# A change to a kernel

A Trainium2 kernel in raw Bass. Each change is traced through the code before it is run; then its result is given, and at the end why.

## The inputs

From the reference program:

~~~python
D_MODEL = 1024
BATCH = 1
SEQ = 1024
DEPTH = 1
D_HEAD = 64
H_SB = 8
H_DSA = 8
H_IDX = 8
D_IDX = 32
SB_W = H_SB * D_HEAD
DSA_W = H_DSA * D_HEAD
IDX_QW = H_IDX * D_IDX
IN_COLS = 3 * SB_W + 3 * DSA_W + IDX_QW + D_IDX + H_IDX + 2 * D_MODEL
D_FF = 4 * D_MODEL
N_META = 16
BLOCK_Q = 128
K_SEL_MAX = 256
ROPE_THETA = 500000.0
RMS_EPS = 1e-6
kernel_name = "hybrid_stickbreak_dsa_gated"
_drawn_inputs = setup_inputs
def setup_inputs(seed: int = 0) -> dict:
    key = jax.random.key(seed)
    ks = jax.random.split(key, 16)
    nrm = lambda k, shape, scale: jax.random.normal(k, shape, jnp.float32) * scale
    return {
        "x": nrm(ks[0], (BATCH, SEQ, D_MODEL), 1.0),
        "meta_tokens": nrm(ks[1], (N_META, D_MODEL), 1.0),
        "w_in": nrm(ks[2], (DEPTH, D_MODEL, IN_COLS), D_MODEL ** -0.5),
        "b_gate": nrm(ks[3], (DEPTH, 2 * D_MODEL), 0.1),
        "w_branch_sb": nrm(ks[4], (DEPTH, SB_W, D_MODEL), SB_W ** -0.5),
        "w_branch_dsa": nrm(ks[5], (DEPTH, DSA_W, D_MODEL), DSA_W ** -0.5),
        "w_out": nrm(ks[6], (DEPTH, D_MODEL, D_MODEL), D_MODEL ** -0.5),
        "g_mix_pre": 1.0 + nrm(ks[7], (DEPTH, D_MODEL), 0.02),
        "g_mix_post": 1.0 + nrm(ks[8], (DEPTH, D_MODEL), 0.02),
        "w_mlp_in": nrm(ks[9], (DEPTH, D_MODEL, D_FF), D_MODEL ** -0.5),
        "w_mlp_out": nrm(ks[10], (DEPTH, D_FF, D_MODEL), D_FF ** -0.5),
        "g_mlp_pre": 1.0 + nrm(ks[11], (DEPTH, D_MODEL), 0.02),
        "g_mlp_post": 1.0 + nrm(ks[12], (DEPTH, D_MODEL), 0.02),
    }
def setup_inputs(seed=0):
    import zlib
    import numpy as np
    out = dict(_drawn_inputs(seed))
    spreads = {}
    factors = {'g_mix_post': 30.502, 'g_mlp_pre': 38.498, 'g_mlp_post': 63.238}
    for name, (base, spread) in spreads.items():
        noise = np.random.default_rng([zlib.crc32(name.encode()), seed]).standard_normal(out[name].shape)
        drawn = base * np.exp(spread * noise) if base else spread * noise
        out[name] = __import__('jax').numpy.asarray(drawn.astype(out[name].dtype))
    for name, factor in factors.items():
        out[name] = (out[name] * factor).astype(out[name].dtype)
    return out
~~~

## The kernel

This version passes the check below. Parts that the changes do not touch are left out, as marked.

~~~python
import itertools
from contextlib import ExitStack
import numpy as np
import concourse.bass as bass
from concourse import mybir
F32, F32R, BF16, I32 = mybir.dt.float32, mybir.dt.float32r, mybir.dt.bfloat16, mybir.dt.int32
ALU, ACT = mybir.AluOpType, mybir.ActivationFunctionType
ds = bass.ds
P = 128
D = 1024
SEQ = 1024
META = 16
T = META + SEQ
KT = D // P
H, DH = 8, 64
HI, DI = 8, 32
# ... lines 17 to 22 left out
HALF = 512
# ... lines 24 to 33 left out
UNITS = [("iA", 0), ("iB", 0), ("iC", 0), ("rq", 0), ("rk", 0)]
# ... lines 35 to 41 left out
THIRDS = [(0, 348), (348, 696), (696, T)]
HALVES = [(META, META + HALF), (META + HALF, T)]
CHUNK = [(u, c0, c1) for u, (kind, p) in enumerate(UNITS) for c0, c1 in (HALVES if kind in ("iB", "rq", "q", "nq", "g") else THIRDS)]
NC_ALL = len(CHUNK)
FIRST_CHUNK = [min(n for n in range(NC_ALL) if CHUNK[n][0] == u) for u in range(U_BRANCH)]
LAST_CHUNK = [max(n for n in range(NC_ALL) if CHUNK[n][0] == u) for u in range(U_BRANCH)]
NC_STEP = FIRST_CHUNK[U_STEP]
ROPE_NO = {n: k for k, n in enumerate(n for n in range(NC_ALL) if UNITS[CHUNK[n][0]][0] in ROPED)}
LO_NO = {n: k for k, n in enumerate(n for n in range(NC_ALL) if UNITS[CHUNK[n][0]][0] not in ("v", "g"))}
CPU = {"iA": LAST_CHUNK[0] + 1}
STORES = []
for n_ in range(NC_ALL):
    kind_ = UNITS[CHUNK[n_][0]][0]
    dmas_ = {"iA": 8, "iC": 4, "v": 1, "g": 1}.get(kind_, 2)
    STORES.append(dmas_ + (STORES[n_ - 2] if n_ >= 2 else 0))
def even_chunks(keys):
    n = -(-keys // HALF)
# ... lines 59 to 69 left out
def pair_of(j):
    t, g, i = JOBS[j]
    return 4 * g + next(n for n, p in enumerate(PAIRS) if i in p)
# ... lines 73 to 76 left out
def pieces(g):
    h, cuts = 8 * g, []
    for n, (start, halves) in enumerate(((5, 2), (7, 1), (9, 2), (11, 1))):
# ... lines 80 to 100 left out
TPN, TP_BANK = {}, []
def tp_take(key, j):
    ring = (4, 5, 6) if j < NJ // 2 + 2 else (4, 5, 6, 0)
    TPN[key] = len(TP_BANK)
    TP_BANK.append(min(ring, key=lambda b: max([n for n, x in enumerate(TP_BANK) if x == b], default=-1)))
# ... lines 106 to 119 left out
SB_NO = {n_: k_ for k_, n_ in enumerate(SB_GROUPS)}
# ... lines 121 to 123 left out
TP_PREV = [max([m_ for m_ in range(n_) if TP_BANK[m_] == b_], default=None) for n_, b_ in enumerate(TP_BANK)]
# ... lines 125 to 137 left out
cost_ = lambda n: 3 * (CHUNK[n][2] - CHUNK[n][1]) * 0.4435
# ... lines 139 to 153 left out
STARTS = [[CHUNK[n_][0] for part_ in parts_ for n_, k_ in part_ if k_ == 0 and FIRST_CHUNK[CHUNK[n_][0]] == n_] for parts_ in FILL]
END_STEP = {CHUNK[n_][0]: j_ for j_ in range(NJ + 5) for part_ in ENDS[j_] for n_ in part_}
# ... lines 156 to 168 left out
USE = {job_: k_ for k_, job_ in enumerate(FIRST)}
def raw_no(j, odd):
    return 4 * (j // 2) + 2 * odd + j % 2
COPY_NO = {job_: k_ for k_, job_ in enumerate(x_ for x_ in FIRST if x_[0] in (1, 6, 5))}
ADD_NO = {job_: k_ for k_, job_ in enumerate(x_ for x_ in FIRST if x_[0] in (2, 7, 3))}
SQUARES = []
for k_, (p_, j_) in enumerate(FIRST):
# ... lines 176 to 179 left out
SQ_NO = {job_: k_ for k_, job_ in enumerate(SQUARES)}
# ... lines 181 to 193 left out
O_W = 16512
O_END = 229312
O_CONST = O_W + 6 * 4096
O_XA = O_CONST + 4608
# ... lines 198 to 211 left out
assert O_OST + 2048 <= O_END
def build(nc, x, meta, w_units, b_gate, g_pre, g_post, g_mlp_pre, g_mlp_post, ident, strict, fill,
          rope_i, rope_d, out):
    with ExitStack() as ctx:
        def at(name, shape, dt, off):
            return nc.alloc_sbuf_tensor_at(name, shape, dt, offset=off)
        def sem(name):
            return ctx.enter_context(nc.semaphore(name))
        def psum(stack, name, shape):
            return stack.enter_context(nc.psum_tensor(name, shape, F32))
        def scratch(name, *shape):
            return nc.dram_tensor(name, shape, F32, kind="Internal").ap()
        q_d, k_d = [scratch(f"q_d{t}", 2, H * DH, SEQ) for t in range(2)], [scratch(f"k_d{t}", 2, H * DH, T) for t in range(2)]
        v_d, iq_d, ik_d = scratch("v_d", 2 * H * DH, T), scratch("iq_d", 2, HI * DI, SEQ), scratch("ik_d", 2, DI, T)
        def head_rows(d, half, g):
            if g < H:
                return d[SB][half, g * DH:(g + 1) * DH, :]
            return d[DS][half].rearrange("(d h) t -> h d t", h=H)[g - H]
        g_d, o_d = scratch("g_d", 2 * D, SEQ), scratch("o_d", H, 2 * DH, SEQ)
        h1_d = nc.dram_tensor("h1_d", (SEQ, D), F32, kind="Internal").ap()
        w_raw = at("w_raw", [P, 2, KT, P], F32, O_W)
        w_hi = at("w_hi", [P, 2, KT, P], F32R, O_W + 8192)
        w_lo = at("w_lo", [P, 2, KT, P], F32R, O_W + 16384)
        idf = at("idf", [P, P], F32, O_CONST)
        idb = at("idb", [P, P], BF16, O_CONST + 512)
        strict_b = at("strict_b", [P, P], BF16, O_CONST + 768)
        fill_f = at("fill_f", [P, P], F32, O_CONST + 1024)
        strict_f = at("strict_f", [P, P], F32, O_CONST + 1536)
        bg = at("bg", [P, 2 * KT], F32, O_CONST + 2048)
        small = at("small", [P, 512], F32, O_CONST + 2560)
        x_hi = at("x_hi", [P, KT, T], F32R, O_XA)
        x_lo = at("x_lo", [P, KT, T], F32R, O_XA + KT * T * 4)
# ... lines 244 to 250 stand in the diff
        def round_unit(act, v, s, use):
            act.wait_ge(raw_landed[s], (use + 1) * 16)
            act.copy(w_hi[:, s], w_raw[:, s]).then_inc(hi_done, 1)
        def rest_unit(pool, v, s):
            pool.wait_ge(hi_done, v + 1)
            pool.tensor_tensor(w_lo[:, s], w_raw[:, s], w_hi[:, s].bitcast(F32), ALU.subtract).then_inc(lo_done, 1)
        def unit_mm(pe, s, a_hi, a_lo, outs, kts=range(KT), a_of=lambda kt: kt, before=None):
            kts = list(kts)
            for kt in kts:
                if before:
                    before(kt)
                for n, (w, a) in enumerate(((w_hi, a_hi), (w_hi, a_lo), (w_lo, a_hi))):
                    for o, c0, c1 in outs:
                        mm = pe.matmul(o, w[:, s, kt, :], a[:, a_of(kt), c0:c1], start=(kt == kts[0] and n == 0),
                                       stop=(kt == kts[-1] and n == 2))
            return mm
        xs = at("xs", [P, NT, D], F32, O_SEL)
# ... lines 268 to 273 stand in the diff
            x_in = [sem(f"n_x{c}") for c in range(NT)]
            xn_done, t_done, h_done, l_done, cast_done = (sem("n_" + n) for n in ("xn", "t", "hi", "lo", "cast"))
            block = st.enter_context(nc.Block())
            def rows(c):
                return LAST if c == NT - 1 else P
            @block.sync
            def _(sp):
                def load_x(c):
                    if c == 0:
                        sp.dma_start(xs[0:META, 0], meta).then_inc(x_in[0], 16)
                        sp.dma_start(xs[META:P, 0], x[0:P - META, :]).then_inc(x_in[0], 16)
                    else:
                        sp.dma_start(xs[0:rows(c), c], x[c * P - META:c * P - META + rows(c), :]).then_inc(x_in[c], 16)
                load_x(0)
                sp.dma_start(g_bc[:], g_pre.broadcast_to([P, D])).then_inc(g_in, 16)
                load_x(1)
# ... lines 290 to 297 stand in the diff
            @block.scalar
            def _(act):
                act.activation(small[:, 30:31], nc.const_aps.tensor(1.0, (P, 1), F32), ACT.Sqrt)
                def first(c):
                    r, s = rows(c), c % 2
                    act.wait_ge(x_in[c], 32 if c == 0 else 16)
                    act.activation(junk1[0:r], xs[0:r, c], ACT.Square, accum_out=small[0:r, s:s + 1]).then_inc(sq_done, 1)
                    act.wait_ge(var_done, c + 1)
                    act.activation(small[0:r, 4 + s:5 + s], small[0:r, 2 + s:3 + s], ACT.Sqrt).then_inc(std_done, 1)
                def second(c):
                    r, s = rows(c), c % 2
                    act.wait_ge(t_done, c + 1)
                    act.copy(x_hi[:, :, c * P:c * P + r], tps[s][:, :, 0:r]).then_inc(h_done, 1)
                first(0)
# ... lines 312 to 319 stand in the diff
                dve.wait_ge(g_in, 16)
                def first(c):
                    r, s = rows(c), c % 2
                    dve.wait_ge(sq_done, c + 1)
                    dve.tensor_scalar(small[0:r, 2 + s:3 + s], small[0:r, s:s + 1], 1.0 / D, EPS, ALU.mult, ALU.add).then_inc(var_done, 1)
                    dve.wait_ge(std_done, c + 1)
                    dve.reciprocal(small[0:r, 6 + s:7 + s], small[0:r, 4 + s:5 + s]).then_inc(r_done, 1)
                    dve.wait_ge(r_done, c + 1)
                    dve.wait_ge(t_done, c - 1) if c >= 2 else None
                    dve.scalar_tensor_tensor(xn[0:r, s], xs[0:r, c], small[0:r, 6 + s:7 + s], g_bc[0:r], ALU.mult, ALU.mult).then_inc(xn_done, 1)
                def second(c):
                    r, s = rows(c), c % 2
                    cols = slice(c * P, c * P + r)
                    dve.wait_ge(h_done, c + 1)
                    dve.tensor_tensor(x_lo[:, :, cols], tps[s][:, :, 0:r], x_hi[:, :, cols].bitcast(F32), ALU.subtract).then_inc(l_done, 1)
                first(0)
                for c in range(1, NT):
                    first(c)
                    second(c - 1)
                second(NT - 1)
                dve.wait_ge(const_in, 48)
                dve.tensor_copy(strict_b[:], strict_f[:]).then_inc(cast_done, 1)
# ... lines 342 to 347 stand in the diff
                    pe.wait_ge(xn_done, c + 1)
                    if c >= 2:
                        pe.wait_ge(l_done, c - 1)
# ... lines 351 to 356 stand in the diff
                    rest_unit(pool, v, v)
        stage_hi = at("stage_hi", [P, 2, HALF], F32R, O_STAGE)
        stage_lo = at("stage_lo", [P, 2, HALF], F32R, O_STAGE + 4096)
        o_raw = [at(f"o_raw{s}", [P, SEQ], F32, O_STAGE + 4096 * s) for s in range(2)]
        q_st = [at(f"q_st{s}", [P, SEQ], F32R, O_QK + s * QK_SET) for s in range(2)]
        k_hi = [at(f"k_hi{s}", [P, T], F32R, O_QK + s * QK_SET + 4096) for s in range(2)]
        k_lo = [at(f"k_lo{s}", [P, T], F32R, O_QK + s * QK_SET + 4096 + 4 * T) for s in range(2)]
        v_raw = at("v_raw", [P, T // 2 + 8], F32, O_VRAW)
        v_hl = at("v_hl", [P, 2, NT, 2 * DH], F32R, O_V)
        a_buf = at("a_buf", [P, 3, T], F32, O_A)
        n_buf = at("n_buf", [P, 2, T + 1], F32, O_N)
        pt_hi = [at(f"pt_hi{n}", [P, (PT_A, PT_B)[n]], F32R, O_PT + 4 * PT_A * n) for n in range(2)]
        pt_lo = [at(f"pt_lo{n}", [P, (PT_A, PT_B)[n]], F32R, O_PT + 4 * (PT_A + PT_B) + 4 * PT_A * n) for n in range(2)]
        o_st = at("o_st", [P, 2, 2 * P], F32, O_OST)
        o_pair = [at(f"o_pair{p}", [P, SEQ], F32, O_XA + (KT + 4 + p) * SEQ * 4) for p in range(4)]
        r_wide = at("r_wide", [P, SEQ], F32, O_SEL)
        r_last = at("r_last", [P, SEQ], F32, O_STAGE + 4096)
        sc = at("sc", [P, STOT], F32, O_SC)
        sel_tmp = at("sel_tmp", [P, T], F32, O_SEL)
        o_hi = at("o_hi", [P, KT, SEQ], F32R, O_XA)
        o_lo = at("o_lo", [P, KT, SEQ], F32R, O_XA + KT * SEQ * 4)
        rp_cos = at("rp_cos", [P, T], F32, O_A)
        rp_sin = at("rp_sin", [P, T], F32, O_A + 4 * T)
        rp_t1 = at("rp_t1", [P, HALF], F32, O_A + 8 * T)
        rp_t2 = at("rp_t2", [P, HALF], F32, O_A + 8 * T + 2048)
        qi = [at(f"qi{h}", [P, SEQ], F32R, off) for h, off in enumerate(
            [O_N, O_N + 4096, O_V, O_V + 4096, O_PT + 4 * T + 8192] + [O_QK + QK_SET + 4096 * k for k in range(3)])]
        ki = at("ki", [P, T], F32R, O_PT)
        relu_b = at("relu_b", [P, 4, HALF], F32, O_PT + 4 * T)
        rp_swp = at("rp_swp", [P, HALF], F32, O_PT + 4 * T + 12288)
        w_t = at("w_t", [HI, SEQ], F32, O_SEL)
        w_tok = at("w_tok", [P, NB * HI], F32, O_PT + 4 * T + 14336)
        NS = NB - 1
        neg, sgn, thr_n = st_bits[:, 0:NS], st_bits[:, 7:14], st_bits[:, 14:21]
# ... lines 391 to 399 stand in the diff
            qi_in = [sem(f"f_qiin{h}") for h in range(HI)]
            s_ready, s_relu, s_acc, search_op = (sem("f_" + n) for n in ("sready", "srelu", "sacc", "search"))
            q_in, v_in = [sem("f_qin0"), sem("f_qin1")], sem("f_vin")
            n_one, z_tp = sem("f_none"), sem("f_ztp")
            z_ready, zs_used, zd_used = sem("f_z"), sem("f_zsused"), sem("f_zdused")
            scan_done, a_done, exp_done, recip = (sem("f_" + n) for n in ("scan", "a", "exp", "recip"))
            tp_ready, tp_hi, tp_free = sem("f_tp"), sem("f_tphi"), sem("f_tpfree")
            sb_hi, sb_lo = sem("f_sbhi"), sem("f_sblo")
            pv_done, o_free, r_spread = sem("f_pv"), sem("f_ofree"), sem("f_rspread")
            o_spilled = [sem("f_ospill0"), sem("f_ospill1")]
            or_in, or_sum, or_hi, or_lo = sem("f_orin"), sem("f_orsum"), sem("f_orhi"), sem("f_orlo")
            top_done = sem("f_top")
            op_hi, op_lo = sem("f_ophi"), sem("f_oplo")
            def pt_of(buf, j, tiles):
                k, i, m = pair_of(j), JOBS[j][2], len(tiles)
                if m == 1:
                    return buf[k % 2][:, pt_at(i, tiles[0][0]):pt_at(i, tiles[0][0]) + P].rearrange("p (c k) -> p c k", c=1)
                at0 = 2 * P * tiles[0][0]
                width = (PT_A, PT_B)[k % 2]
                whole = buf[k % 2][:, 0:width - P].rearrange("p (c b k) -> p c b k", b=2, k=P)
                assert at0 + 2 * P * m <= width - P and pt_at(i, tiles[-1][0]) < width - P
                return whole[:, tiles[0][0]:tiles[0][0] + m, i % 2, :]
            def o_part(k):
                return bk[7 if k < 4 * H or k % 2 == 0 else 1][:, 0:2 * P]
            def pair_cols(k):
                e, o = PAIRS[k % 4]
                return slice(e * P, (o + 1) * P)
            def sum_col(j):
                t, g, i = JOBS[j]
                return 128 + 16 * ((g - H) // 2) + 2 * i + g % 2
            block = st.enter_context(nc.Block())
            @block.sync
            def _(sp):
                def store(n):
                    u, c0, c1 = CHUNK[n]
# ... lines 435 to 440 left out
                    sp.wait_ge(hi_evac, n + 1)
                    for half, src in ((0, hi), (1, lo)):
                        if half == 1:
                            if kind in ("v", "g"):
                                break
                            sp.wait_ge(lo_evac, LO_NO[n] + 1)
# ... lines 447 to 540 left out
            def _(pool):
                def rest_chunk(n):
                    u = CHUNK[n][0]
                    if n in LO_NO:
                        b, w = n % 2, CHUNK[n][2] - CHUNK[n][1]
                        pool.wait_ge(hi_evac, n + 1)
                        pool.tensor_tensor(stage_lo[:, b, 0:w], stage_lo[:, b, 0:w].bitcast(F32), stage_hi[:, b, 0:w].bitcast(F32),
                                           ALU.subtract).then_inc(lo_evac, 1)
                    if n == LAST_CHUNK[u]:
                        rest_unit(pool, u + 2, u % 2)
                def rest_turned(j):
                    for k, tiles in enumerate(groups(JOBS[j][2])[:2]):
# ... lines 553 to 577 left out
            def _(pe):
                def bank_read(n):
                    kind = UNITS[CHUNK[n][0]][0]
                    if kind in ("v", "g") or n >= NC_STEP:
                        pe.wait_ge(hi_evac, n + 1)
                    elif kind in ROPED:
                        pe.wait_ge(rope_t1, ROPE_NO[n] + 1)
                    else:
                        pe.wait_ge(lo_evac, LO_NO[n] + 1)
                def project(n, kt):
                    u, c0, c1 = CHUNK[n]
                    b, s = n % 2, u % 2
                    if kt == 0:
                        if n == FIRST_CHUNK[u]:
                            pe.wait_ge(lo_done, u + 1)
                        if n >= 2:
                            bank_read(n - 2)
                    for k, (w, a) in enumerate(((w_hi, x_hi), (w_hi, x_lo), (w_lo, x_hi))):
                        mm = pe.matmul(pj[b][:, 0:c1 - c0], w[:, s, kt, :], a[:, kt, c0:c1], start=kt == 0 and k == 0,
                                       stop=kt == KT - 1 and k == 2)
                    if kt == KT - 1:
                        mm.then_inc(pj_done, 1)
                def index_score(m):
# ... lines 601 to 605 left out
                    pe.matmul(bk[2 + m % 4][:, 0:c1 - c0], qi[h][:, i * P:(i + 1) * P], ki[:, c0:c1], start=True,
# ... lines 607 to 614 left out
                def values(g):
                    pe.wait_ge(v_in, 32 * (g + 1))
                    for half in range(2):
# ... lines 618 to 620 left out
                        for m in range(5 - half):
                            at0 = META + (m - 1) * P if half == 0 else m * P
                            cols = slice(0, META) if (half, m) == (0, 0) else slice(at0, at0 + P)
                            mm = pe.transpose(bk[TP_BANK[n]][0:cols.stop - cols.start, m * DH:(m + 1) * DH], v_raw[row:row + DH, cols],
                                              idf[row:row + DH, row:row + DH])
                        mm.then_inc(tp_ready, 1)
                def scores(j):
# ... lines 628 to 632 left out
                    for m, (c0, c1) in enumerate(ZCH[i]):
# ... lines 634 to 638 left out
                        dst = bk[2 + z % 2][:, 0:c1 - c0]
                        masked = t == SB and c1 == keys
                        pe.matmul(dst, q, k_hi[s][:, c0:c1], start=True, stop=False)
                        mm = pe.matmul(dst, q, k_lo[s][:, c0:c1], start=False, stop=not masked)
                        if masked:
                            mm = pe.matmul(dst[:, c1 - c0 - P:c1 - c0], idb[:], strict_b[:], start=False, stop=True)
                        mm.then_inc(z_ready, 1)
                def turn(j):
# ... lines 647 to 651 left out
                    for k, tiles in enumerate(groups(i)):
                        n = TPN["p", j, k]
                        turn_bank(n)
                        for m, (slot, r, col) in enumerate(tiles):
                            mm = pe.transpose(bk[TP_BANK[n]][0:r, m * P:(m + 1) * P], a_buf[:, j % 3, col:col + r], idf[:])
                        mm.then_inc(tp_ready, 1)
                def turn_sums(p):
                    pe.wait_ge(r_spread, p + 1)
                    for half in range(2):
                        n = TPN["r", p, half]
                        turn_bank(n)
                        for m in range(4):
                            i = 4 * half + m
                            mm = pe.transpose(bk[TP_BANK[n]][:, m * P:(m + 1) * P], r_wide[:, i * P:(i + 1) * P], idf[:])
                        mm.then_inc(tp_ready, 1)
                def product(k, slots):
                    g, (e, o) = k // 4, PAIRS[k % 4]
                    hi, lo = pt_hi[k % 2], pt_lo[k % 2]
                    first, last = slots[0] == 0, slots[-1] == o + 1
                    if first and k == 4 * H + 1:
                        bank_read(NC_ALL - 2 + (1 + NC_ALL) % 2)
                    elif first and k:
                        pe.wait_ge(o_free, k if k <= 4 * H else k - 1)
                    for slot in slots:
                        for i in (e, o):
                            if slot % 4 == 0 and slot < i + 2:
                                n = TPN["p", 8 * g + BLOCKS.index(i), slot // 4]
                                if n in SB_NO:
                                    pe.wait_ge(sb_lo, SB_NO[n] + 1)
                                else:
                                    pe.wait_ge(tp_free, DVE_NO[n] + 1)
                        r = META if slot == 0 else P
                        if slot <= e + 1:
                            dst, cols = o_part(k), slice(2 * P * slot, 2 * P * slot + 2 * P)
                        else:
                            dst, cols = o_part(k)[:, P:2 * P], slice(pt_at(o, slot), pt_at(o, slot) + P)
                        for w in (hi, lo):
                            mm = pe.matmul(dst, v_hl[0:r, g % 2, slot, :], w[0:r, cols], start=slot == 0 and w is hi,
                                           stop=slot == o + 1 and w is lo)
                    if last:
# ... lines 692 to 698 stand in the diff
                                mm = pe.transpose(bk[7][:, i * HI:(i + 1) * HI], w_t[:, i * P:(i + 1) * P], idf[0:HI, 0:HI])
                            mm.then_inc(wt_t, 1)
                        for m in INDEX_AT[n][kt]:
                            if m == 0:
                                pe.wait_ge(ki_in, 64)
                            index_score(m)
                pe.wait_ge(s_relu, HI * NCH)
                pe.wait_ge(z_tp, 3)
                values(0)
                for j in range(NJ + 5):
                    if j < NJ:
                        scores(j)
                    for k, slots in PRODUCTS[j][0]:
                        product(k, slots)
                    for n, kt in FILL[j][0]:
                        project(n, kt)
                    if 2 <= j < NJ + 2:
                        turn(j - 2)
                    if j % NB == 4 and j // NB + 1 < 2 * H:
                        values(j // NB + 1)
                    if j in PAIR_AT:
                        turn_sums(PAIR_AT.index(j))
                    for n, kt in FILL[j][1]:
                        project(n, kt)
                    for k, slots in PRODUCTS[j][1]:
                        product(k, slots)
            def value_parts(g, half, n, part):
                d, m = slice(DH * part, DH * part + DH), 5 - half
                src = bk[TP_BANK[n]][:, 0:m * DH].rearrange("p (c d) -> p c d", c=m)
                return (slice(None), g % 2, slice(5 * half, 5 * half + m), d), src
            @block.scalar
            def _(act):
                def evacuate(n):
                    u, c0, c1 = CHUNK[n]
                    kind, p = UNITS[u]
                    b, w = n % 2, c1 - c0
                    act.wait_ge(pj_done, n + 1)
                    if kind in ROPED:
# ... lines 737 to 739 left out
                        act.copy(rp_swp[0:64, 0:w], pj[b][64:P, 0:w])
                        act.copy(rp_swp[64:P, 0:w], pj[b][0:64, 0:w]).then_inc(swapped, 1)
                    if n >= 2:
                        act.wait_ge(stored[b], 16 * STORES[n - 2])
                    if kind in ROPED:
                        act.wait_ge(rope_r, ROPE_NO[n] + 1)
                        act.copy(stage_hi[:, b, 0:w], rp_t1[:, 0:w]).then_inc(hi_evac, 1)
                    elif kind == "v":
                        act.copy(stage_hi[:, b, 0:w].bitcast(F32), pj[b][:, 0:w]).then_inc(hi_evac, 1)
                    elif kind == "g":
                        act.activation(stage_hi[:, b, 0:w].bitcast(F32), pj[b][:, 0:w], ACT.Sigmoid, bias=bg[:, p:p + 1]).then_inc(hi_evac, 1)
                    else:
                        if kind == "iC":
                            m0 = max(c0, META)
                            act.copy(w_t[:, m0 - META:c1 - META], pj[b][96:96 + HI, m0 - c0:w])
                        if u >= U_STEP:
                            act.copy(stage_lo[:, b, 0:w].bitcast(F32), pj[b][:, 0:w])
                        act.copy(stage_hi[:, b, 0:w], pj[b][:, 0:w]).then_inc(hi_evac, 1)
                    if n == LAST_CHUNK[u]:
                        round_unit(act, u + 2, u % 2, (u + 2) // 2)
                def relu(m):
# ... lines 761 to 764 left out
                    act.activation(relu_b[:, m % 4, 0:c1 - c0], bk[2 + m % 4][:, 0:c1 - c0], ACT.Relu).then_inc(s_relu, 1)
                def sticks(j):
                    t, g, i = JOBS[j]
                    keys = KEYS[i]
                    for m, (c0, c1) in enumerate(ZCH[i]):
                        z = Z_END[j] - len(ZCH[i]) + m
                        src = bk[2 + z % 2][:, 0:c1 - c0]
# ... lines 772 to 789 left out
                def round_weights(j):
                    t, g, i = JOBS[j]
                    for k, tiles in enumerate(groups(i)):
# ... lines 793 to 796 left out
                        src = bk[TP_BANK[n]][:, 0:m * P].rearrange("p (c k) -> p c k", c=m)
# ... lines 798 to 833 left out
                for n in range(NC_STEP):
                    for kt in range(KT):
                        for m in INDEX_AT[n][kt]:
# ... lines 837 to 865 left out
            def _(dve):
                def rotate(n):
                    u, c0, c1 = CHUNK[n]
# ... lines 869 to 874 left out
                    if r:
                        dve.wait_ge(lo_evac, LO_NO[n])
                    dve.tensor_tensor(rp_t1[:, 0:w], pj[b][:, 0:w], rp_cos[:, c0:c1], ALU.mult).then_inc(rope_t1, 1)
# ... lines 878 to 881 left out
                def rest(n):
                    u, c0, c1 = CHUNK[n]
# ... lines 884 to 887 left out
                    if kind in ROPED:
                        rotate(n)
                        dve.wait_ge(hi_evac, n + 1)
                        dve.tensor_tensor(stage_lo[:, b, 0:w], rp_t1[:, 0:w], stage_hi[:, b, 0:w].bitcast(F32), ALU.subtract).then_inc(lo_evac, 1)
                    else:
                        dve.wait_ge(hi_evac, n + 1)
                        dve.tensor_tensor(stage_lo[:, b, 0:w], pj[b][:, 0:w], stage_hi[:, b, 0:w].bitcast(F32), ALU.subtract).then_inc(lo_evac, 1)
# ... lines 895 to 904 left out
                def select():
# ... lines 906 to 920 left out
                    for j, b in enumerate(range(1, NB)):
# ... lines 922 to 928 left out
                    for j, b in enumerate(range(1, NB)):
# ... lines 930 to 933 left out
                    for j, b in enumerate(range(1, NB)):
# ... lines 935 to 937 left out
                    for bit in reversed(range(BITS)):
# ... lines 939 to 941 left out
                        for j, b in enumerate(range(1, NB)):
# ... lines 943 to 953 left out
                    for j, b in enumerate(range(1, NB)):
# ... lines 955 to 957 left out
                    for j, b in enumerate(range(1, NB)):
# ... lines 959 to 965 left out
                    for j, b in enumerate(range(1, NB)):
# ... lines 967 to 1002 left out
                def logits(j):
# ... lines 1004 to 1010 left out
                    for m, (c0, c1) in enumerate(ZCH[i]):
# ... lines 1012 to 1017 left out
                        dve.tensor_tensor_reduce(n_buf[:, s, c0:c1], bk[2 + z % 2][:, 0:c1 - c0], mask,
# ... lines 1019 to 1023 left out
                def scale_pair(p):
# ... lines 1025 to 1028 left out
                    for half in range(2):
                        n = TPN["r", p, half]
                        src, cols = bk[TP_BANK[n]][:], slice(half * HALF, (half + 1) * HALF)
# ... lines 1032 to 1036 left out
                def rest_weights(j):
                    t, g, i = JOBS[j]
                    for k, tiles in enumerate(groups(i)):
# ... lines 1040 to 1043 left out
                        dve.tensor_tensor(pt_of(pt_lo, j, tiles), bk[TP_BANK[n]][:, 0:m * P].rearrange("p (c k) -> p c k", c=m), pt_of(pt_hi, j, tiles).bitcast(F32),
# ... lines 1045 to 1056 left out
                for n in range(NC_STEP):
                    for kt in range(KT):
                        if n == W_AT and kt == 0:
                            dve.wait_ge(wt_t, 1)
                            dve.tensor_copy(w_tok[:], bk[7][:, 0:NB * HI]).then_inc(wt_done, 1)
                            dve.wait_ge(wt_done, 1)
                        for m in INDEX_AT[n][kt]:
# ... lines 1064 to 1066 left out
                for q in range(3):
                    dve.memset(bk[4 + q][:], 0.0).then_inc(z_tp, 1)
                for q in range(2):
                    dve.memset(n_buf[:, q, T:T + 1], 1.0).then_inc(n_one, 1)
                dve.wait_ge(n_one, 2)
                rest_values(0)
                search, spent, due = select(), 0.0, 0.0
                for j in range(NJ + 6):
                    if 1 <= j < NJ + 1 and JOBS[j - 1][0] == SB:
                        stick(j - 1)
                    if j > NJ // 2 and j % 16 == 0:
                        reciprocals((j - NJ // 2) // 16 - 1)
                    if j < NJ and JOBS[j][0] == DS:
                        logits(j)
                    if j < NJ + 5:
                        for n in ENDS[j][0]:
                            rest(n)
                    due += SEARCH[j][0]
                    while spent < due:
                        spent += next(search, 1e9)
                    if 2 <= j < NJ + 2:
                        rest_weights(j - 2)
                    for k in (OUT_AT[j - 1] if j else ()):
                        if k >= 4 * H:
                            add_bottom(k)
                    if j % NB == 4 and j // NB + 1 < 2 * H:
                        rest_values(j // NB + 1)
                    if j in PAIR_AT:
                        scale_pair(PAIR_AT.index(j))
                    if j < NJ + 5:
                        for n in ENDS[j][1]:
                            rest(n)
# ... lines 1099 to 1104 stand in the diff
        m_lo = at("m_lo", [P, KT, SEQ], F32R, O_RB + KT * SEQ * 4)
        O_TOP = O_RB + 2 * KT * SEQ * 4
        f_d = scratch("f_d", FF // 2, 7, P, HALF)
        raw3 = at("raw3", [P, D], F32, O_TOP)
        raw_ring = [raw3[:]] + [w_raw[:, s].rearrange("p k n -> p (k n)") for s in (U_OUT % 2, (U_OUT + 1) % 2)]
        ring_in = [sem(f"t_raw{r}") for r in range(3)]
        V0 = U_OUT + 2
        def load_ring(sp, v):
            sp.wait_ge(lo_done, v - 2)
            r = (v - V0) % 3
            sp.dma_start(raw_ring[r], w_units[v * P:(v + 1) * P, :]).then_inc(ring_in[r], 16)
        def wide(name, off):
            return at(name, [P, D], F32R, off)
        row_hi = [w_hi[:, (U_OUT + k) % 2].rearrange("p k n -> p (k n)") for k in range(2)]
        row_lo = [w_lo[:, (U_OUT + k) % 2].rearrange("p k n -> p (k n)") for k in range(2)]
        row_hi += [wide(f"row_hi{k}", O_XA + (k - 2) * 8192)[:] for k in range(2, KT)]
        row_lo += [wide(f"row_lo{k}", O_XA + (k - 2) * 8192 + 4096)[:] for k in range(2, KT)]
        O_SLOTS, O_MH, O_ML = O_XA + 49152, O_RB, O_RB + KT * SEQ * 4
        HT = KT // 2
        gb = at("gb", [P, 2, D], F32, O_SEL)
        rr, nn = at("rr", [P, 2, D], F32, O_BACK), at("nn", [P, 2, D], F32, O_BACK + 8192)
        t2_raw, t3_raw = (at(n, [P, HT, HALF], F32, O_BACK + 16384 + 8192 * i) for i, n in enumerate(("t2_raw", "t3_raw")))
        m_raw = at("m_raw", [P, KT, SEQ], F32, O_ML)
        t_hi = [at(f"t_hi{i}", [P, HT, HALF], F32R, O_XA + 16384 * i) for i in range(3)]
        t_lo = [at(f"t_lo{i}", [P, HT, HALF], F32R, O_XA + 16384 * i + 8192) for i in range(3)]
        junk_m = at("junk_m", [P, D], F32, O_SLOTS + 12288)
        slot_at = [O_SLOTS, O_SLOTS + 4096, O_SLOTS + 8192, O_W + 8192, O_W + 12288, O_SLOTS + 12288]
        s_hi = [at(f"s_hi{r}", [P, HT, P], F32R, o) for r, o in enumerate(slot_at)]
        s_lo = [at(f"s_lo{r}", [P, HT, P], F32R, o + 2048) for r, o in enumerate(slot_at)]
        unit_at = [O_W, O_W + 4096, O_TOP, O_TOP + 4096, O_BACK + 4096, O_BACK + 8192]
        u_raw = [at(f"u_raw{r}", [P, KT, P], F32, o) for r, o in enumerate(unit_at)]
        s13 = [at(f"s13_{x}", [P, HT, P], F32, O_W + 20480 + 2048 * x) for x in range(2)]
        s24 = [at(f"s24_{x}", [P, HT, P], F32, O_SEL + 4096 + 2048 * x) for x in range(2)]
        def pair_of_tiles(name, off):
            return [at(f"{name}{x}", [P, HALF], F32, off + 2048 * x) for x in range(2)]
# ... lines 1140 to 1143 left out
        QP = 4
        f_raw = [at(f"f_raw{r}", [P, QP, HALF], F32, O_ML + 16384 * r) for r in range(2)]
        f_hi = [at(f"f_hi{r}", [P, QP, HALF], F32R, O_XA + 16384 * r) for r in range(2)]
        f_lo = [at(f"f_lo{r}", [P, QP, HALF], F32R, O_XA + 16384 * r + 8192) for r in range(2)]
        v_hi = [at(f"v_hi{r}", [P, QP, HALF], F32R, O_MH + 16384 * r) for r in range(2)]
        v_lo = [at(f"v_lo{r}", [P, QP, HALF], F32R, O_MH + 16384 * r + 8192) for r in range(2)]
        b_raw = {n: at(f"b{n}", [P, QP, HALF], F32, o) for n, o in ((11, O_ML + 8192), (12, O_W), (22, O_TOP), (21, O_BACK + 16384))}
        t13 = at("t13", [P, QP, HALF], F32, O_ML + 24576)
        t24 = at("t24", [P, QP, HALF], F32, O_SEL)
# ... lines 1153 to 1157 left out
        with ExitStack() as st:
            bank = [psum(st, f"bank{i}", [P, 2 * HALF]) for i in range(4)]
            half_bank = [bank[i // 2][:, i % 2 * HALF:(i % 2 + 1) * HALF] for i in range(8)]
            g_in5 = [sem("b_g0"), sem("b_g1")]
            br_done, br_free, add_done, mh_done, ml_done = (sem("b_" + n) for n in ("mm", "free", "add", "mh", "ml"))
# ... lines 1163 to 1182 left out
            block = st.enter_context(nc.Block())
            stat = lambda q, t: small[:, 32 + 8 * q + t:33 + 8 * q + t]
            TSUM_NO = {(p, c): 4 * c + n for c in range(FF // 8) for n, p in enumerate((5, 6, 7, 4))}
# ... lines 1186 to 1204 left out
            def _(sp):
# ... lines 1206 to 1222 left out
                sp.wait_ge(lo_done, U_MLP)
# ... lines 1224 to 1247 left out
                def load_b(n, c):
                    row = (U_MLP + FF + 8 * c) * P
                    part = w_units[row:row + 8 * P, :].rearrange("(q two p) n -> two p q n", two=2, p=P)[n // 10 - 1]
                    sp.dma_start(b_raw[n][:], part[:, :, (n % 10 - 1) * HALF:(n % 10) * HALF]).then_inc(b_in[n], 16)
# ... lines 1252 to 1338 left out
                for t in range(4, NB):
                    parts = ((0, D),) if t < NB - 1 else ((0, HALF), (HALF, D))
# ... lines 1341 to 1346 left out
            def _(pool):
# ... lines 1348 to 1352 left out
                for v in range(V0, U_MLP):
                    pool.wait_ge(hi_done, v + 1)
                    pool.tensor_tensor(row_lo[v - U_OUT], raw_ring[(v - V0) % 3], row_hi[v - U_OUT].bitcast(F32), ALU.subtract).then_inc(lo_done, 1)
# ... lines 1356 to 1379 left out
            def _(pe):
                for k in range(KT):
                    u = U_BRANCH + k
                    pe.wait_ge(lo_done, u + 1)
                    if k >= 2:
                        pe.wait_ge(br_free, k - 1)
                    for t in range(2):
                        outs = [(bank[2 * (k % 2) + t][:, c * HALF:(c + 1) * HALF], c * HALF, (c + 1) * HALF) for c in range(2)]
                        mm = unit_mm(pe, u % 2, o_hi, o_lo, outs, kts=range(4 * t, 4 * t + 4),
                                     before=lambda kt: pe.wait_ge(last_out, 2) if k == 0 and kt == KT - 1 else None)
                    mm.then_inc(br_done, 1)
                def row_pass(ps, a_hi, a_lo, k, cols, first, last):
                    for n, (a, w) in enumerate(((a_hi, row_hi[k]), (a_lo, row_hi[k]), (a_hi, row_lo[k]))):
                        for c in range(2):
                            mm = pe.matmul(ps[:, c * HALF:(c + 1) * HALF], a[:, cols], w[:, c * HALF:(c + 1) * HALF],
                                           start=first and n == 0, stop=last and n == 2)
                    return mm
                def mix_tile(t, ks):
                    for k in ks:
                        if t == 0:
                            pe.wait_ge(lo_done, U_OUT + k + 1)
                            pe.wait_ge(ml_done, k + 1)
                        mm = row_pass(mix_ps[t], m_hi[:, k], m_lo[:, k], k, slice(t * P, (t + 1) * P), k == 0, k == KT - 1)
                    if k == KT - 1:
                        mm.then_inc(mix_done, 1)
                def turn(t):
# ... lines 1406 to 1408 left out
                    for j in range(KT):
                        mm = pe.transpose(turn_ps[:, j, :], nn[:, t % 2, j * P:(j + 1) * P], idf[:])
                    mm.then_inc(turned, 1)
                def operand(p):
                    one, two = slice(0, HALF), slice(HALF, SEQ)
# ... lines 1414 to 1419 left out
                def inner(k):
# ... lines 1421 to 1458 left out
                    for n, (b_hi, b_lo) in enumerate(operand(p)):
                        for i, (w, b) in enumerate(((s_hi, b_hi), (s_hi, b_lo), (s_lo, b_hi))):
                            mm = pe.matmul(dst, w[r][:, n, :], b, start=p in (1, 2, 5) and n == 0 and i == 0,
                                           stop=n == HT - 1 and i == 2, skip_group_check=True)
                    mm.then_inc(product, 1)
                def outer(i):
                    p, c = SECOND[i]
                    r = i % 2
                    for t in range(QP):
# ... lines 1468 to 1476 left out
                        for q in range(QP):
# ... lines 1478 to 1480 left out
                            for n, (a, w) in enumerate(((f_hi, v_hi), (f_lo, v_hi), (f_hi, v_lo))):
                                mm = pe.matmul(dst, a[r][:, q, t * P:(t + 1) * P], w[r][:, q, :],
                                               start=p in (1, 5, 2) and q == 0 and n == 0,
                                               stop=q == QP - 1 and n == 2, skip_group_check=True)
                        mm.then_inc(tile_done, 1)
# ... lines 1486 to 1506 left out
            def _(act):
                def round_ring(v):
                    r, use = (v - V0) % 3, (v - V0) // 3
                    act.wait_ge(ring_in[r], use * 16 + 16)
                    act.copy(row_hi[v - U_OUT], raw_ring[r]).then_inc(hi_done, 1)
# ... lines 1512 to 1523 left out
                def round_second(i, h):
# ... lines 1525 to 1535 left out
                    act.copy(f_hi[i % 2][:, halves(h)], f_raw[i % 2][:, halves(h)]).then_inc(fh, 1)
                act.wait_ge(last_out, 1)
                act.copy(o_hi[:, KT - 1, :], o_pair[3][:]).then_inc(last_hi, 1)
                for k in range(KT):
                    u = U_BRANCH + k
                    act.wait_ge(br_done, k + 1)
                    round_unit(act, u + 2, u % 2, (u + 2) // 2)
# ... lines 1543 to 1663 left out
                for t in range(4, NB):
                    act.wait_ge(acc_done, 4 * (N2 - 2) + t - 3)
                    act.wait_ge(sq_sum, 2 * NB + t)
                    act.activation(junk[:, HALF:D], acc[:, t, HALF:D], ACT.Square, accum_out=stat(12, t)).then_inc(sq_sum, 1)
                for t in range(4, NB):
                    act.wait_ge(acc_done, 4 * (N2 - 1) + t - 3)
                    act.wait_ge(sq_sum, 2 * NB + t + 4)
                    act.activation(junk[:, 0:HALF], acc[:, t, 0:HALF], ACT.Square, accum_out=stat(8, t)).then_inc(sq_sum, 1)
                    last_root(t)
            @block.vector
            def _(dve):
# ... lines 1675 to 1818 left out
                def rest_second(i, h):
# ... lines 1820 to 1824 left out
                    dve.tensor_tensor(f_lo[r][:, halves(h)], f_raw[r][:, halves(h)], f_hi[r][:, halves(h)].bitcast(F32), ALU.subtract).then_inc(fl, 1)
# ... lines 1826 to 1875 left out
                def outer_add(i, t):
                    p, c = SECOND[i]
                    a, b = TO_HALF[p]
                    dst = acc[:, 4 * a + t, b * HALF:(b + 1) * HALF]
# ... lines 1880 to 1897 left out
                def right_gain(t):
                    dve.tensor_tensor(scaled[t][:, HALF:D], acc[:, t, HALF:D], g_fin[:, HALF:D], ALU.mult).then_inc(scaled_done, 1)
                    dve.wait_ge(sq_sum, 2 * NB + t + 1)
                    dve.tensor_scalar(stat(13, t), stat(12, t), 1.0 / D, EPS, ALU.mult, ALU.add).then_inc(var_done, 1)
                def left_gain(t):
                    dve.wait_ge(acc_done, 4 * (N2 - 1) + t - 3)
                    dve.tensor_tensor(scaled[t][:, 0:HALF], acc[:, t, 0:HALF], g_fin[:, 0:HALF], ALU.mult).then_inc(scaled_done, 1)
                def final_row(t):
# ... lines 1906 to 1911 left out
                    for c0, c1 in ((0, D),) if t < NB - 1 else ((0, HALF), (HALF, D)):
# ... lines 1913 to 1939 left out
    def unit(rows, c0, w=P):
# ... lines 1941 to 1990 left out
~~~

## The check

Each version is built for the chip and then run in the instruction-level simulator with its race detector on. The run must end, and the outputs must be finite and agree with the reference within bounds. A version can fail by a data race, a semaphore race, a deadlock, NaN or inf, wrong values, a read of memory that it has not written, or a refusal by the build. The simulator fills memory that was never written with NaN and refuses most reads of bytes that still belong to an earlier tile.

## Change 1, to the kernel above

~~~diff
--- before.py
+++ after.py
@@ -244,7 +244,7 @@
         counted = at("counted", [P, STOT], mybir.dt.uint8, O_SEL)
         mask0, st_bits = small[:, 256:256 + KEYS[0]], small[:, 400:464]
         raw_landed = [sem("raw_landed0"), sem("raw_landed1")]
-        hi_done, lo_done = sem("hi_done"), sem("lo_done")
+        hi_done, lo_done, pj_done = sem("hi_done"), sem("lo_done"), sem("f_pj")
         def load_unit(sp, v, s):
             sp.wait_ge(lo_done, v - 1)
             sp.dma_start(w_raw[:, s], w_units[ds(v * P, P), :].rearrange("p (k n) -> p k n", k=KT)).then_inc(raw_landed[s], 16)
@@ -268,6 +268,8 @@
         xn = at("xn", [P, 2, D], F32, O_SEL + NT * D * 4)
         g_bc = at("g_bc", [P, D], F32, O_SEL + NT * D * 4 + 8192)
         junk1 = at("junk1", [P, D], F32, O_SEL + NT * D * 4 + 12288)
+        two_blocks = ExitStack()
+        pj = [psum(two_blocks, f"pj{i}", [P, HALF]) for i in range(2)]
         with ExitStack() as st:
             tps = [psum(st, f"n_tps{i}", [P, KT, P]) for i in range(2)]
             const_in, id_in, g_in, sq_done, var_done, std_done, r_done = (sem("n_" + n) for n in ("const", "id", "g", "sq", "var", "std", "r"))
@@ -290,8 +292,8 @@
                 sp.dma_start(idf[:], ident).then_inc(id_in, 16)
                 for c in range(2, NT):
                     load_x(c)
-                    if c in (3, 5):
-                        v = (c - 3) // 2
+                    if c in (2, 5):
+                        v = (c - 2) // 3
                         sp.dma_start(w_raw[:, v], w_units[v * P:(v + 1) * P, :].rearrange("p (k n) -> p k n", k=KT)).then_inc(raw_landed[v], 16)
                 for t, src in ((fill_f, fill), (strict_f, strict), (bg, b_gate)):
                     sp.dma_start(t[:], src).then_inc(const_in, 16)
@@ -312,8 +314,8 @@
                 for c in range(1, NT):
                     first(c)
                     second(c - 1)
-                    if c in (5, 7):
-                        round_unit(act, (c - 5) // 2, (c - 5) // 2, 0)
+                    if c in (4, 7):
+                        round_unit(act, (c - 4) // 3, (c - 4) // 3, 0)
                 second(NT - 1)
             @block.vector
             def _(dve):
@@ -342,6 +344,17 @@
                 dve.tensor_copy(idb[:], idf[:]).then_inc(cast_done, 1)
             @block.tensor
             def _(pe):
+                def first_chunk(n, kts):
+                    u, c0, c1 = CHUNK[n]
+                    if kts[0] == 0:
+                        pe.wait_ge(lo_done, u + 1)
+                        pe.wait_ge(l_done, -(-c1 // P))
+                    for kt in kts:
+                        for k, (w, a) in enumerate(((w_hi, x_hi), (w_hi, x_lo), (w_lo, x_hi))):
+                            mm = pe.matmul(pj[n][:, 0:c1 - c0], w[:, u, kt, :], a[:, kt, c0:c1], start=kt == 0 and k == 0,
+                                           stop=kt == KT - 1 and k == 2)
+                    if kts[-1] == KT - 1:
+                        mm.then_inc(pj_done, 1)
                 pe.wait_ge(id_in, 16)
                 for c in range(NT):
                     r, s = rows(c), c % 2
@@ -351,6 +364,8 @@
                     for kt in range(KT):
                         mm = pe.transpose(tps[s][:, kt, 0:r], xn[0:r, s, kt * P:(kt + 1) * P], idf[0:r, 0:r])
                     mm.then_inc(t_done, 1)
+                    if c >= 5:
+                        first_chunk((c - 5) // 2, range(4 * ((c - 5) % 2), 4 * ((c - 5) % 2) + 4))
             @block.gpsimd
             def _(pool):
                 for v in range(2):
@@ -391,9 +406,8 @@
         cur, cand, cnt, keep = st_bits[:, 21:28], st_bits[:, 28:35], st_bits[:, 35:42], st_bits[:, 42:49]
         need, thr = st_bits[:, 50:57], st_bits[:, 57:64]
         with ExitStack() as st:
-            bk = [psum(st, f"bk{i}", [P, HALF]) for i in range(8)]
-            pj = bk[0:2]
-            pj_done, hi_evac, lo_evac = sem("f_pj"), sem("f_hi"), sem("f_lo")
+            bk = pj + [psum(st, f"bk{i}", [P, HALF]) for i in range(2, 8)]
+            hi_evac, lo_evac = sem("f_hi"), sem("f_lo")
             stored = [sem("f_stored0"), sem("f_stored1")]
             tab_in, swapped, rope_t1, rope_t2, rope_r = (sem("f_" + n) for n in ("tab", "swapped", "t1", "t2", "r"))
             ki_in, wt_t, wt_done = sem("f_kiin"), sem("f_wtt"), sem("f_wtok")
@@ -692,7 +706,8 @@
                         mm.then_inc(pv_done, 1)
                 for n in range(NC_STEP):
                     for kt in range(KT):
-                        project(n, kt)
+                        if n >= 2:
+                            project(n, kt)
                         if n == W_AT and kt == 0:
                             pe.wait_ge(hi_evac, LAST_CHUNK[2] + 1)
                             for i in range(NB):
@@ -1099,6 +1114,7 @@
                     due += SEARCH[j][1]
                     while spent < due:
                         spent += next(search, 1e9)
+        two_blocks.close()
         gate = at("gate", [P, 2, 2, SEQ], F32, O_BACK)
         gated = at("gated", [P, 2, 2, SEQ], F32, O_BACK + 16384)
         m_hi = at("m_hi", [P, KT, SEQ], F32R, O_RB)
~~~

### Trace

1. The diff, in order.
- Semaphores: `pj_done` ("f_pj") is now made beside `hi_done` and `lo_done`. The later creation goes.
- PSUM: `pj` becomes two [P, 512] F32 tensors held in a new stack `two_blocks`, allocated before `tps`.
- SP, first block: units 0 and 1 are loaded at c = 2 and 5, instead of 3 and 5.
- ACT, first block: `round_unit` runs at c = 4 and 7, instead of 5 and 7.
- PE, first block: new `first_chunk`, called for c >= 5 after the transposes. It touches pj[0], pj[1], w_hi, w_lo, x_hi, x_lo, `lo_done`, `l_done` and `pj_done`.
- Second block: `bk = pj + [...]` for 2 to 7.
- PE, second block: `project` is skipped for n < 2.
- `two_blocks.close()` comes after the second block.

2. Index arithmetic. SP: c=2 gives v=0, c=5 gives (5-2)//3 = 1. ACT: c=4 gives 0, c=7 gives 1. Each unit is loaded once and rounded once, with use 0 waiting for `raw_landed[s]` >= 16. Those increments come from one DMA per semaphore in this block. The next load into slot 0, unit 2, waits `lo_done` >= 1 in `load_unit`, so it follows Pool's read of w_raw. Holds.

3. Chunks. `UNITS[0]` is iA, which uses THIRDS, so CHUNK[0] = (0, 0, 348), CHUNK[1] = (0, 348, 696), CHUNK[2] = (0, 696, 1040). The loop c = 0..8 (T = 1040 = 8*128 + 16) gives:
- c=5: n=0, kts 0..3.
- c=6: n=0, kts 4..7.
- c=7: n=1, kts 0..3.
- c=8: n=1, kts 4..7.
`start` falls on kt 0, k 0, and `stop` on kt 7, k 2. `pj_done` therefore ends the first block at 2, exactly the two increments that the skipped `project(0, *)` and `project(1, *)` would have made.

4. Are the operands of chunk 0 complete? `pe.wait_ge(l_done, -(-c1 // P))` gives 3 for c1 = 348, covering columns 0..383. `l_done` is raised only by DVE's `second(c)`, which first does `dve.wait_ge(h_done, c + 1)`, so x_hi by ACT is ordered too. Chunk 1 needs ceil(696/128) = 6, columns 0..767. The call at c=6 makes no wait of its own, but PE has already passed both on its queue. All column ranges are written.

5. Are the weights complete? `pe.wait_ge(lo_done, u + 1)` is `lo_done` >= 1. Pool raises it in `rest_unit(pool, 0, 0)` after `hi_done` >= 1, which ACT raises with the copy to w_hi[:, 0]. The slot index `u` is 0 for both chunks, and u % 2 is also 0. Does anything overwrite w_hi[:, 0] early? Unit 1 goes to slot 1. Unit 2's `round_unit` sits in `evacuate` at n == LAST_CHUNK[0] = 2, behind `pj_done` >= 3. Chunk 2 still reads slot 0, and that wait covers it.

6. Could the new waits close a cycle? At c=5 PE has issued the transposes of 0..5 before it waits. `lo_done` >= 1 needs ACT to reach the end of its c=4 trip: first(4), second(3), then `round_unit`. second(3) needs `t_done` >= 4, already met; first(4) needs DVE's `var_done` 5. DVE's first(4) needs only `sq_done`, `std_done`, its own `r_done` and `t_done` >= 3, and it sits behind second(2), which needs `h_done` 3. All of this is reachable from transposes 0..3. At c=7, `l_done` >= 6 comes from second(5), behind first(6), which needs `t_done` >= 5; second(5) needs `t_done` 6. PE had in any case waited `l_done` >= c-1 = 6 at the top of that trip. ACT's wait on raw_landed[0] rests on an SP queue that has no wait in front of it in the printed lines. No cycle.

7. PSUM room. First block: pj takes 2 banks, and each `tps` of 8*128*4 = 4096 bytes takes 2, so 6 of 8. Second block: pj 2 plus six more = 8. Third block: four tensors of 2 banks = 8, and pj must be free. `two_blocks.close()` stands outside the `with` and before `bank`, and the release order is nested: tps released, bk2..7 released, pj released last. The tensor names pj0, pj1 and bk2..bk7 do not clash.

8. Does a transpose between the two halves of a chunk destroy its partial sum? The Trainium skill's PSUM page says that `first_mm` clears has_written bits over one 2 KiB bank and the written quadrants. pj[0] and pj[1] each fill a bank, and the transposes write only tps, so the bits for chunk 0 stay set from c=5 to c=6. In this block ACT and DVE read only `tps[s]`, so no engine collides with PE on the pj banks. Groups open in other banks during a transpose already occur between `project` and `index_score`. Each output is 348 wide, under 512.

9. tps now probably sits in banks 2 to 5 and those are reused by bk2..bk5. The two blocks are separate `nc.Block()` contexts. The first block's old tps space was likewise rewritten by `project(0, 0)` with no wait on `l_done`, so whatever orders the end of a block must order this reuse; the Trainium skill does not say how a block ends. The printed `memset` of bk[4..6] still precedes their use for turning. Later use of bank 0 for turning follows 512-wide iB and rq chunks, so that bank's columns get written by matmuls.

10. Second block consumers. `evacuate(0)` waits `pj_done` >= 1, which is already 2: the data is there since both increments hang on the last matmul of their chunks. No semaphore race on `pj_done` is seen here: PE is the only printed incrementer, each increment hangs on a matmul, and its matmuls complete in order. At n=2, `project` does `bank_read(0)`, the wait that protects pj[0] from being overwritten before it is evacuated. n=3 does `bank_read(1)`. The wait `lo_done` >= u+1 at FIRST_CHUNK[0] is lost with project(0, 0), but PE already made it in the first block; for unit 1 it stays, since its first chunk is n=3. `W_AT` and `INDEX_AT` stay outside the new `if`, so no index score is dropped. Some of these consumers (the rotate head, rest head) are left out, but the counts in `pj_done` keep the same meaning.

11. Legality. The matmul operands are F32R SBUF tiles of the same shapes as in `project`, with F32 PSUM output. `kts` is a range, so `kts[0]` and `kts[-1]` work. The semaphore total is unchanged. No new SBUF is taken; w_hi, w_lo and x_hi are not aliased by xs, xn or junk1, which sit at O_SEL onwards and already coexisted with them in this block.

12. Weighing. No fault came up. The riskiest new access is PE reading x_lo and x_hi columns 348..695 while DVE and ACT are still filling later columns. It is closed by `pe.wait_ge(l_done, -(-c1 // P))`, and column ranges of blocks 6 to 8 are disjoint from the read. What remains open is how the builder treats PSUM tensors living across two blocks. The forecast is that the version will pass.

Verdict before the run: it passes the check (chance of passing: 91 in 100).

### Result

The version passed the check. It also gave the right result on a Trainium2 chip.

## Why change 1 passed

A near version read memory that it had not written, or went out of bounds:

~~~text
RuntimeError: Attempt to read data for psum tensor bk0 (id: 5) accessed memory that's potentially conflicting with
  - n_first0 (line 221, 
~~~

From that version to this one:

~~~diff
--- before.py
+++ after.py
@@ -269,6 +269,7 @@
         g_bc = at("g_bc", [P, D], F32, O_SEL + NT * D * 4 + 8192)
         junk1 = at("junk1", [P, D], F32, O_SEL + NT * D * 4 + 12288)
+        two_blocks = ExitStack()
+        pj = [psum(two_blocks, f"pj{i}", [P, HALF]) for i in range(2)]
         with ExitStack() as st:
-            first_ps = [psum(st, f"n_first{i}", [P, HALF]) for i in range(2)]
             tps = [psum(st, f"n_tps{i}", [P, KT, P]) for i in range(2)]
             const_in, id_in, g_in, sq_done, var_done, std_done, r_done = (sem("n_" + n) for n in ("const", "id", "g", "sq", "var", "std", "r"))
@@ -351,5 +352,5 @@
                     for kt in kts:
                         for k, (w, a) in enumerate(((w_hi, x_hi), (w_hi, x_lo), (w_lo, x_hi))):
-                            mm = pe.matmul(first_ps[n][:, 0:c1 - c0], w[:, u, kt, :], a[:, kt, c0:c1], start=kt == 0 and k == 0,
+                            mm = pe.matmul(pj[n][:, 0:c1 - c0], w[:, u, kt, :], a[:, kt, c0:c1], start=kt == 0 and k == 0,
                                            stop=kt == KT - 1 and k == 2)
                     if kts[-1] == KT - 1:
@@ -406,6 +407,5 @@
         need, thr = st_bits[:, 50:57], st_bits[:, 57:64]
         with ExitStack() as st:
-            bk = [psum(st, f"bk{i}", [P, HALF]) for i in range(8)]
-            pj = bk[0:2]
+            bk = pj + [psum(st, f"bk{i}", [P, HALF]) for i in range(2, 8)]
             hi_evac, lo_evac = sem("f_hi"), sem("f_lo")
             stored = [sem("f_stored0"), sem("f_stored1")]
@@ -1115,4 +1115,5 @@
                     while spent < due:
                         spent += next(search, 1e9)
+        two_blocks.close()
         gate = at("gate", [P, 2, 2, SEQ], F32, O_BACK)
         gated = at("gated", [P, 2, 2, SEQ], F32, O_BACK + 16384)
~~~

The rule comes from the near version's message: data written through one tensor was refused when read as another, `psum tensor bk0` against `n_first0`. That version wrote chunks 0 and 1 through `first_ps`, allocated on the first block's stack, then took all of `bk`, with `pj = bk[0:2]`, anew. The skipped `project` calls left the first reads of `bk0` with no write under that name. The reading instruction is not named; likely it is `evacuate(0)` or the rotate of chunk 0.

Here `pj = [psum(two_blocks, ...)]` is allocated before `tps` and outside both `with` blocks. `first_chunk` writes `pj[n]`, `bk = pj + [...]` keeps the same objects for the evacuation, and `two_blocks.close()` frees them before the third block takes 4 tensors of 2 banks, all 8.

The other likely break is the count. The `mm.then_inc(pj_done, 1)` of `first_chunk` runs twice and replaces the increments of the two skipped `project` chunks, so the count in `act.wait_ge(pj_done, n + 1)` still fits. `pe.wait_ge(l_done, -(-c1 // P))` gives 3 and 6, covering columns up to 348 and 696. The partial sum of chunk 0 survives the transposes between its two halves because `tps` lies in other banks; the skill page on PSUM limits a `first_mm` clear to one bank.

The trace in hindsight. The forecast was right. Step 7 (one allocation, closed after the second block) with steps 3 and 10 (two increments, same tensors) decided it. Step 8 holds, its precedent included: at `n == W_AT and kt == 0` the printed transposes into `bk[7]` stand between `project(n, kt)` and `index_score(m)`, while the group of `project` is still open in its `pj` bank. The bank rule carries that step. Step 9 rests on guesses: where `tps` lands and how a block ends. Step 10 leans on left-out heads of `rotate` and `rest`. The pass settles, for the simulator, step 12's doubt about PSUM tensors living across two blocks; the chip run gave the right result too.

To carry over. When matmuls move into an earlier block while their readers stay in a later one, check that writer and reader use one PSUM tensor whose allocation spans both blocks, not two tensors that merely may share a bank, and that the completion count is unchanged.
